# A change to a kernel

A Trainium2 kernel in raw Bass. Each change is traced through the code before it is run; then its result is given, and at the end why.

## The inputs

From the reference program:

~~~python
D_MODEL = 1024
BATCH = 1
SEQ = 1024
DEPTH = 1
CHUNK = 64
D_MIX = D_MODEL
RET_WIDTH = D_MIX // 2
RET_HEADS = 4
RET_DK = RET_WIDTH // RET_HEADS
RET_DV = RET_WIDTH // RET_HEADS
ROPE_BASE = 10000.0
GLA_WIDTH = D_MIX - RET_WIDTH
GLA_HEADS = 4
GLA_KEY_WIDTH = GLA_WIDTH // 2
GLA_DK = GLA_KEY_WIDTH // GLA_HEADS
GLA_DV = GLA_WIDTH // GLA_HEADS
GLA_GATE_RANK = 16
GLA_GATE_TAU = 16.0
D_FF = 4 * D_MODEL
LN_EPS = 1e-5
DEEPNORM_ALPHA = (2.0 * DEPTH) ** 0.25
DEEPNORM_BETA = (8.0 * DEPTH) ** -0.25
IN_SPLITS = (RET_WIDTH, RET_WIDTH, RET_WIDTH, RET_WIDTH,
             GLA_KEY_WIDTH, GLA_KEY_WIDTH, GLA_WIDTH, GLA_WIDTH, GLA_GATE_RANK)
D_IN_PROJ = sum(IN_SPLITS)
VALUE_SLOTS = (2, 6)
_first_inputs = first_inputs
_narrow_inputs = first_inputs
MEM_LEN = 256
D_MIX_2 = D_MODEL
SSD_WIDTH = D_MIX_2 // 2
SSD_HEAD_DIM = 64
SSD_HEADS = SSD_WIDTH // SSD_HEAD_DIM
SSD_GROUPS = 2
SSD_HEADS_PER_GROUP = SSD_HEADS // SSD_GROUPS
SSD_STATE = 128
SSD_CONV = 4
def setup_inputs(seed=0):
    out = dict(first_inputs(seed))
    for name, value in second_inputs(seed + 1).items():
        if name != "x":
            out[name + "_2"] = value
    return out
def setup_inputs(seed=0):
    import zlib
    import numpy as np
    out = dict(_drawn_inputs(seed))
    spreads = {}
    factors = {}
    for name, (base, spread) in spreads.items():
        noise = np.random.default_rng([zlib.crc32(name.encode()), seed]).standard_normal(out[name].shape)
        drawn = base * np.exp(spread * noise) if base else spread * noise
        out[name] = jnp.asarray(drawn.astype(out[name].dtype))
    for name, factor in factors.items():
        out[name] = (out[name] * factor).astype(out[name].dtype)
    return out
~~~

## The kernel

This version passes the check below. Parts that the changes do not touch are left out, as marked.

~~~python
from contextlib import ExitStack
import numpy as np
import concourse.bass as bass
from concourse import mybir
P = 128
SEQ = 1024
D = 1024
TT = SEQ // P
KT = D // P
HALF = 512
CHUNK = 64
EPS = 1e-5
# ... lines 13 to 45 left out
MIX2.update(dt=[(1536, 8)], s5rg=[(1544, 512)], rgg=[(2056, 256)])
# ... lines 47 to 61 left out
def shape_constants():
    f = np.float32
    pos = np.arange(SEQ, dtype=f)
    inv = (1.0 / (f(10000.0) ** np.linspace(0.0, 1.0, 64, dtype=f))).astype(f)
    ang = (pos[None, :] * inv[:, None]).astype(f).astype(np.float64)
    rope = np.empty((P, 2, SEQ), f)
# ... lines 68 to 84 left out
    iota1 = np.ones((P, 1), f) * (np.arange(SEQ, dtype=f))[None, :]
    return {"k_rope": rope, "k_ret": ret, "k_gla": gla, "k_base": base, "k_decay": k_decay, "k_iota": iota1,
            "block_decay": [float(np.exp(lg[h] * P)) for h in range(4)]}
def program(nc, I, out, block_decay):
    ctx = ExitStack()
    with ctx:
# ... lines 91 to 95 left out
        XT = sb("XT", [P, 2, KT, SEQ], F16)
        Hf = sb("Hf", [P, 8192])
        H = Hf[:, :].bitcast(F16).rearrange("p (l k n) -> p l k n", l=2, k=KT)
        WS = sb("WS", [P, 2, 2048])
        WB = sb("WB", [P, 2, 2, 4096], F16)
        S = sb("S", [P, 15, 1024])
# ... lines 102 to 122 left out
        tmp_full = sem("tmp_full")
# ... lines 124 to 137 left out
        silu_c = sem("silu_c")
        modc_ready = sem("modc_ready")
        par_in = {n: sem(f"par_{n}") for n in ("ret", "gla", "ln1", "ln2", "rg", "s5", "iota", "ln1_2", "ln2_2", "ln3_2")}
        rows_ready = sem("rows_ready")
        mix_a = sem("mix_a")
        mix_v = sem("mix_v")
        stored = sem("stored")
        last_rows = sem("last_rows")
        w_out, w_ff1, w_ff2 = (I[k][0] for k in ("w_out", "w_ff1", "w_ff2"))
        w_out2, w1_2, w2_2 = (I[k][0] for k in ("w_out_2", "mlp_w1_2", "mlp_w2_2"))
        w_ada = I["w_ada"].rearrange("p (c j n) -> p c j n", c=12, j=8)
        def by_k(w):
            return w.rearrange("(k p) n -> p k n", p=P)
        NF = 4096 // HALF
        def wide(c, n=HALF):
            return WB[:, c % 2, :, 0:8 * n].rearrange("p l (k n) -> p l k n", k=8)
        def deep(c):
            return WB[:, c % 2, :, :].rearrange("p l (k n) -> p l k n", k=4)
        def rank_pair(hf, l):
            return WB[:, 0, 0, hf * 128:(hf + 1) * 128].rearrange("p (k l n) -> p k l n", k=4, l=2)[:, :, l, :]
        names = ["glr"] + [f"ret{h}" for h in range(4)]
        for pr in range(2):
            names += [f"gg{pr}", f"gla{pr}"]
        names += ["out0", "out1"]
        C = {n: i for i, n in enumerate(names)}
        C["mlp1"] = len(names)
        C["end1"] = C["mlp1"] + 2 * NF
        names2 = ["z", "ssd0", "dt", "wk0", "wk1", "ssd1", "wv0", "wv1", "s5rg", "rgg", "o2_0", "o2_1",
                  "wq0", "wq1", "wo0", "wo1"]
        for i, n in enumerate(names2):
            C[n] = C["end1"] + i
        C["mlp2"] = C["end1"] + len(names2)
        N_CHUNKS = C["mlp2"] + 2 * NF
        N_ENGINES = 3
        def unit(mem, i, n=1):
            return mem[:, i:i + n, :].rearrange("p a n -> p (a n)")
        RU = {n: unit(S, i) for n, i in dict(qr=0, kr=1, qh=2, kh=3, sw=4, cos=5, sin=6, v=7, g0=10).items()}
        RU.update({n: unit(R, i) for n, i in dict(qd=0, kn=1, a=2, rs=3, on=4, g1=5).items()})
        RU["sw"], RU["swk"] = unit(S, 4), unit(R, 6)
        RU["mask"] = lambda h: S[:, 11, h * P:(h + 1) * P]
        RU["qdec"] = lambda h: S[:, 11, (4 + h) * P:(5 + h) * P]
        GU = {n: unit(S, i) for n, i in dict(q=0, k=1, b=2, bm=3, glr=8, kn=10).items()}
        GU.update({n: unit(R, i) for n, i in dict(eb=0, ebl=1, p1=2, p2=3, e1=4, e2=5).items()})
        GU.update(v=unit(S, 4, 2), gg=unit(R, 6, 2), on=unit(R, 4, 2), gw=S[:, 11, 512:768],
                  masks=S[:, 11, 0:512].rearrange("p (a n) -> p a n", a=4),
                  a=unit(S, 0, 4).rearrange("p (h t f n) -> p h t f n", h=2, t=TT, f=2),
                  st=unit(S, 6, 2).rearrange("p (c n) -> p c n", n=P))
        ret_units, gla_units = RU, GU
        def ret_wide(h):
            return 6 + 9 * h
        def gla_wide(pr):
            return 47 + 15 * pr
        LATE_JOBS = (4, 16, 25, 34, 43, 55, 56, 57)
        ADA = [Hf[:, q * 2048:(q + 1) * 2048] for q in range(4)]
        ADA += [XT[:, :, :, :].rearrange("p l k n -> p (l k n)").bitcast(F32)[:, q * 2048:(q + 1) * 2048]
                for q in (1, 3)] + [unit(S, 0, 2), unit(S, 2, 2)]
        ADA_CHUNK = (0, 2, 1, 3)
        QUADS = [(0, 0), (0, 1), (4, 0), (4, 1)]
        LATE = [Hf[:, 2048:4096], Hf[:, 6144:8192]]
        LATE_SUM = LATE[0][:, 0:HALF]
        GATE_ROWS = {0: (9, 0), 1: (9, 1), 6: (12, 0), 7: (12, 1)}
        def mod_columns(chunk):
            v = {0: 0, 1: 1, 3: 2, 4: 3}[chunk // 2]
            return MODC[:, v, 4 * (chunk % 2):4 * (chunk % 2) + 4], col("b_mod", 8 * v + 4 * (chunk % 2), 4)
        def ret_side(h, what, g):
            return 16 + 10 * h + {"sc": 0, "kt": 2, "u": 4, "o": 6, "mt": 8}[what] + g
        def gla_side(pr):
            return 56 + 24 * pr
        WIDE = {"out": 70}
        SIDE = {"out": 104, "mlp1": 120}
        PIECES = {"mlp1": 128, "o2": 156, "wo": 188}
        def mv_ret(h, what):
            return 3 * h + {"rot": 1, "states": 2, "gated": 3}[what]
        def mv_gla(pr, what):
            return 12 + 4 * pr + {"sums": 1, "scaled": 2, "states": 3, "gated": 4}[what]
        def ma_gla(pr, i):
            return 2 * pr + i + 1
        def ret_v_jobs(h):
            return range(ret_wide(h) + 5, ret_wide(h) + 9)
        def ret_qk_jobs(h):
            at = ret_wide(h)
            return (at + 1 if h == 0 else at, at + 2, at + 3, at + 4)
        def need_wide(eng, j):
            eng.wait_ge(evac[j % 4], j // 4 + 1)
        def need_wide_all(eng, jobs):
            for j in jobs:
                need_wide(eng, j)
        def need_side(eng, k):
            eng.wait_ge(evac[4 + k % 4], k // 4 + 1)
        def need_side_done(eng, k):
            eng.wait_ge(side_done, k + 1)
        XU = XT[:, :, :, :].rearrange("p l k n -> p (l k n)").bitcast(F32).rearrange("p (a n) -> p a n", a=8)
        YZ = unit(S, 0, 4).rearrange("p (t n) -> p t n", t=TT)
        SSD_T = [S[:, 4 + f, :] for f in range(4)]
        XDT = unit(S, 4, 2).rearrange("p (t n) -> p t n", t=TT)
        XN = unit(S, 8, 2).rearrange("p (t n) -> p t n", t=TT)
        BN = S[:, 10, :]
        RAW = [S[:, 11, :], S[:, 12, :]]
        WT = [S[:, 11, i * HALF:(i + 1) * HALF] for i in range(2)]
        PREV = [S[:, 12, i * 256:(i + 1) * 256] for i in range(2)]
        XD = [S[:, 12, 512 + i * 256:768 + i * 256] for i in range(2)]
        LA = [Hf[:, 7168 + i * HALF:7168 + (i + 1) * HALF] for i in range(2)]
        DT = Hf[:, 3584:3648].rearrange("p (t h) -> p t h", t=TT)
        ADT = Hf[:, 3648:3712].rearrange("p (t h) -> p t h", t=TT)
# ... lines 242 to 321 left out
        s5_rows = sem("s5_rows")
# ... lines 323 to 328 left out
        S5_Y = [S[:, 2, :], S[:, 4, :]]
# ... lines 330 to 335 left out
        PAIRS = SEQ // 2
        half = lambda x, i, n=PAIRS: x[:, i * PAIRS:i * PAIRS + n]
        by_parity = lambda x: x.rearrange("p (c a) -> p a c", a=2)
        SB5 = dict(cos=[half(S[:, 14, :], 0), Hf[:, 6144:6656]], sin=[half(S[:, 14, :], 1), Hf[:, 6656:7168]],
                   iota=half(S[:, 13, :], 0), ph=half(S[:, 13, :], 1), turns=Hf[:, 2304:2816],
                   gre=[half(S[:, 7, :], i) for i in range(2)], gim=[half(S[:, 8, :], i) for i in range(2)],
                   part=half(S[:, 9, :], 0), cross=half(S[:, 9, :], 1),
# ... lines 343 to 348 left out
        def _(sp):
# ... lines 350 to 358 left out
            def load_late(i):
                for hf in range(2):
                    sp.wait_ge(*((late_used, 3) if i == 7 and hf == 0 else (job_done, LATE_JOBS[i - 1] + 1)))
                    sp.dma_start(LATE[hf].rearrange("p (j n) -> p j n", j=4),
                                 w_ada[:, 4 + i, 4 * hf:4 * hf + 4, :]).then_inc(late_in[hf], 16)
            def stage(c, hf, parts):
                sp.wait_ge(w_stage_free, 2 * c + hf + 1)
                for k, (dst, src) in enumerate(parts):
                    d = sp.dma_start(dst, src)
                    d.then_inc(w_loaded[hf], 16)
            def wide_chunk(c, pieces):
                width = sum(n for _, _, n in pieces)
                for hf in range(2):
                    dst = WS[:, hf, 0:4 * width].rearrange("p (k n) -> p k n", k=4)
                    at, parts = 0, []
                    for src, first, n in pieces:
                        parts.append((dst[:, :, at:at + n], by_k(src)[:, 4 * hf:4 * hf + 4, first:first + n]))
                        at += n
                    stage(c, hf, parts)
# ... lines 378 to 439 left out
        def _(pool):
            pool.sem_inc(w_stage_free, 2)
            def split(slot, hi_done, parts=1):
                n = 2048 // parts
                for hf in range(2):
                    pool.wait_ge(w_hi, hi_done + hf)
                    for i in range(parts):
# ... lines 447 to 451 left out
            def gate_columns(c, n):
                need_wide(pool, LATE_JOBS[n])
# ... lines 454 to 466 left out
            def split_narrow(c, width):
                n = 4 * width
                for hf in range(2):
                    pool.wait_ge(w_hi, 2 * c + 1 + hf)
                    hi, lo = (rank_pair(hf, 0), rank_pair(hf, 1)) if c == C["glr"] else (
                        WB[:, c % 2, l, hf * n:(hf + 1) * n] for l in range(2))
                    pool.tensor_tensor(lo, WS[:, hf, 0:n], hi, ALU.subtract).then_inc(w_stage_free, 1)
# ... lines 474 to 495 left out
            while c < N_CHUNKS:
                if c in (C["mlp1"], C["mlp2"]):
# ... lines 498 to 505 left out
                    if gated:
                        split(c % 2, 2 * (c + 14) + 1)
                        need_wide(pool, LATE_JOBS[6])
                        need_wide(pool, LATE_JOBS[7])
# ... lines 510 to 533 left out
        def _(pe):
# ... lines 535 to 586 left out
            def late_job(i):
                assert J[0] == LATE_JOBS[i], (i, J)
                vector_job(lambda hf: LATE[hf], lambda hf: (late_in[hf], 16 * (i + 1)), late_used)
            def late_total(i):
                assert J[0] == LATE_JOBS[i], (i, J)
# ... lines 592 to 624 left out
            late_job(0)
# ... lines 626 to 704 left out
                                mm = pe.matmul(PS[:, b, u * P:(u + 1) * P], RU["kn"][:, n:n + P],
                                               RU["v"][:, n:n + P], start=True, stop=True, skip_group_check=True)
                            side_end(mm)
                    if j == 4:
                        for g in range(2):
                            b = side_bank()
                            if g == 0:
                                pe.wait_ge(mix_v, mv_ret(h, "states"))
                            for u in range(4):
                                n = (4 * g + u) * P
                                mm = pe.matmul(PS[:, b, u * P:(u + 1) * P], RU["a"][:, n:n + P],
                                               RU["v"][:, n:n + P], start=True, stop=(4 * g + u == 0),
                                               skip_group_check=True)
                                if 4 * g + u:
                                    mm = pe.matmul(PS[:, b, u * P:(u + 1) * P], RU["qd"][:, n:n + P],
                                                   RU["rs"][:, n:n + P], start=False, stop=True,
                                                   skip_group_check=True)
                            side_end(mm)
                    if j == 7:
                        if h < 3:
                            chunk_used()
                        if h == 3:
                            pe.wait_ge(w_split, C["gla0"] + 1)
                            for jj in range(4):
                                project_job(wide(C["gla0"]), jj)
                        pe.wait_ge(mix_v, mv_ret(h, "gated"))
                        for g in range(2):
                            b = side_bank()
                            for u in range(4):
                                n = (4 * g + u) * P
                                mm = pe.transpose(PS[:, b, u * P:(u + 1) * P], RU["on"][:, n:n + P], IDENT)
                            side_end(mm)
            reads_done()
            GU = gla_units
            def early_out(pr, t):
                if pr == 1:
                    early_rows(C["out0"], H, t, pieces + 12)
            for pr in range(2):
                pe.wait_ge(w_split, C[f"gla{pr}"] + 1)
                W = wide(C[f"gla{pr}"])
                if pr == 0:
                    project_job(W, 4)
                pe.wait_ge(par_in["gla"], 48)
                for hf in range(2):
                    b = side_bank()
                    side_end(pe.matmul(PS[:, b, :], GU["gw"][0:32, pr * P:(pr + 1) * P],
                                       GU["glr"][0:32, hf * HALF:(hf + 1) * HALF], start=True, stop=True))
                for j in range(5 * (pr == 0), 8):
                    project_job(W, j)
                chunk_used()
                v_jobs = range(J[0] - 4, J[0])
                if pr == 0:
                    late_job(5)
                v3 = GU["v"].rearrange("p (t n) -> p t n", t=TT)
                early_out(pr, 0)
                pe.wait_ge(mix_v, mv_gla(pr, "scaled"))
                for g in range(2):
                    b = side_bank()
                    for u in range(4):
                        n = (4 * g + u) * P
                        mm = pe.transpose(PS[:, b, u * P:(u + 1) * P], GU["ebl"][:, n:n + P], IDENT)
                    side_end(mm)
                for j in range(TT):
                    b = side_bank()
                    hh, r = j % 2, slice(64 * (j % 2), 64 * (j % 2) + 64)
                    for u in range(2):
                        t = 2 * (j // 2) + u
                        for f, (ks, qs) in enumerate((("e2", "p1"), ("e1", "p2"))):
                            at = (2 * u + f) * P
                            mm = pe.matmul(PS[:, b, at:at + P], GU[ks][r, t * P:(t + 1) * P],
                                           GU[qs][r, t * P:(t + 1) * P], start=True, stop=True,
                                           skip_group_check=True)
                    side_end(mm)
                need_wide_all(pe, v_jobs)
                for g in range(4):
                    b = side_bank()
                    if g == 0:
                        need_side(pe, K[0] - 10)
                        need_side(pe, K[0] - 9)
                    for u in range(4):
                        c = 8 * (g // 2) + 2 * u + g % 2
                        r, t = slice(64 * (c % 2), 64 * (c % 2) + 64), c // 2
                        for hh in range(2):
                            mm = pe.matmul(PS[64 * hh:64 * hh + 64, b, u * P:(u + 1) * P],
                                           GU["kn"][r, t * P + 64 * hh:t * P + 64 * hh + 64],
                                           v3[r, t, hh * P:(hh + 1) * P], start=True, stop=True,
                                           skip_group_check=True)
                    side_end(mm)
                if pr == 0:
                    late_job(6)
                    late_job(7)
                early_out(pr, 1)
                early_out(pr, 2)
                for g in range(4):
                    b = side_bank()
                    if g == 0:
                        pe.wait_ge(mix_v, mv_gla(pr, "states"))
                    for u in range(4):
                        t = 4 * (g % 2) + u
                        for hh in (g // 2,):
                            at = u * P
                            for f in range(2):
                                mm = pe.matmul(PS[:, b, at:at + P], GU["a"][:, hh, t, f, :],
                                               v3[:, t, hh * P:(hh + 1) * P], start=(f == 0), stop=False,
                                               skip_group_check=True)
                            for cc in range(2):
                                c = 2 * t + cc
                                if c == 0:
                                    continue
                                r = slice(64 * hh, 64 * hh + 64)
                                mm = pe.matmul(PS[64 * cc:64 * cc + 64, b, at:at + P],
                                               GU["eb"][r, c * 64:c * 64 + 64], GU["st"][r, c, :],
                                               start=False, stop=True, skip_group_check=True)
                    side_end(mm)
                early_out(pr, 3)
                if pr == 0:
                    pe.wait_ge(w_split, C["gg1"] + 1)
                    for j in range(4):
                        gate_job(1, j)
                    chunk_used()
                pe.wait_ge(mix_v, mv_gla(pr, "gated"))
                on3 = GU["on"].rearrange("p (t n) -> p t n", t=TT)
                for hh in range(2):
                    for hf in range(2):
                        transpose_rows(lambda t: on3[:, t, :], 4 * hf, hh)
            reads_done()
            pieces += 8 + 8
            def rows_gemm(A, ks, t, cols, W):
                b = wide_bank()
                mm = gemm(PS[:, b, 0:cols[1] - cols[0]], lambda k: hilo(A, ks[k], t * P, (t + 1) * P),
                          lambda k: hilo(W, ks[k], *cols), len(ks))
                mm.then_inc(job_done, 1)
                J[0] += 1
            def transpose_half(hf, src):
                for k in range(KT):
                    transpose_rows(src, 4 * hf, k)
            def out_projection(c0, A, src, ks=range(KT), started=False):
                for n, t in OUT_ORDER:
                    if t in (0, 4):
                        pe.wait_ge(w_split, c0 + n + 1)
                    if c0 == C["o2_0"] and n == 0 and t in (0, 4):
                        pe.wait_ge(s5_rows, 1 + t // 4)
# ... lines 847 to 869 left out
            out_projection(C["out0"], H, lambda t: S[:, 2 + t % 4, :], started=True)
            pieces += 16
            def mlp(c0, src, last, rest_at):
# ... lines 873 to 878 left out
                def down_job(W, j, par):
                    t, n = j // 2, j % 2
                    b = wide_bank()
                    gemm(PS[:, b, :], lambda k: (H[:, 0, 4 * par + k, t * P:(t + 1) * P],
                                                 H[:, 1, 4 * par + k, t * P:(t + 1) * P]),
# ... lines 884 to 1071 left out
            def s5_inputs(j):
                tile = slice(j * P, (j + 1) * P)
# ... lines 1074 to 1078 left out
            for n in range(2):
                pe.wait_ge(w_split, C[f"o2_{n}"] + 1)
                for t in range(TT):
# ... lines 1082 to 1086 left out
                    rows_gemm(H, range(4), t, (0, HALF), wide(C[f"o2_{n}"]))
            glu = S[:, 12, 512:1024].rearrange("p (k e) -> p k e", k=2)
            def glu_gate(f, hf, k):
                b = 4 + (SIDE["glu"] + 2 * f + hf) % 4
                return pe.matmul(PS[:, b, :], glu[:, k, f * P:(f + 1) * P], half(S5_Y[k], hf),
                                 start=(k == 0), stop=(k == 1), skip_group_check=True)
            for jj in range(8):
                tile = slice(jj * P, (jj + 1) * P)
# ... lines 1095 to 1110 left out
                if jj == 0:
                    pe.wait_ge(s5_bt_in, 16)
                    b = side_bank()
                    for g in range(8):
                        t = slice(g * P, (g + 1) * P)
# ... lines 1116 to 1143 left out
            out_projection(C["o2_0"], H, lambda t: R[:, t, :], range(4, 8))
# ... lines 1145 to 1160 left out
            def between(h, q):
# ... lines 1162 to 1172 left out
                else:
                    early_rows(C["wo0"], H, q, pieces + 12)
# ... lines 1175 to 1214 left out
            out_projection(C["wo0"], H, lambda t: R[:, t, :], started=True)
# ... lines 1216 to 1218 left out
        def _(act):
# ... lines 1220 to 1275 left out
            def load_late(i):
                for hf in range(2):
                    if i:
                        act.wait_ge(*((late_used, 1) if i == 1 and hf == 0 else (job_done, LATE_JOBS[i - 1] + 1)))
# ... lines 1280 to 1314 left out
            for h in range(-1, 4):
                nxt = h < 3
                if nxt:
                    if h >= 0:
                        act.wait_ge(mix_v, mv_ret(h, "rot"))
                    for j in range(4):
# ... lines 1321 to 1332 left out
                        c = slice((j % 2) * HALF, (j % 2 + 1) * HALF)
# ... lines 1334 to 1371 left out
            def queries_keys():
                for j in range(4):
                    b = wide_in()
                    dst = GU["q"] if j < 2 else GU["k"]
                    act.activation(dst[:, (j % 2) * HALF:(j % 2 + 1) * HALF], PS[:, b, :], ACT.Copy,
                                   scale=(0.125 if j < 2 else 1.0) * UNSCALE).then_inc(evac[b], 1)
            GU = gla_units
            queries_keys()
            barrier(2)
            act.dma_start(S[:, 11, 0:512].rearrange("p (a b n) -> p a b n", a=2, b=2),
                          I["k_gla"]).then_inc(par_in["gla"], 16)
            for l in range(2):
                act.dma_start(S[16 * l:16 * l + 16, 11, 512:768], I["gla_gate_w"][0]).then_inc(par_in["gla"], 16)
            def load_x(hf):
                t = slice(4 * hf, 4 * hf + 4)
                act.dma_start(R[:, t, :], I["x"][0].rearrange("(t p) f -> p t f", p=P)[:, t, :]).then_inc(x_in[hf], 16)
            GU = gla_units
            v3 = GU["v"].rearrange("p (t n) -> p t n", t=TT)
            for pr in range(2):
                k0 = gla_side(pr)
                if pr == 1:
                    act.wait_ge(mix_v, mv_gla(0, "gated"))
                    gates(0)
                K[0] = k0
                for hf in range(2):
                    b = side_in()
                    z = GU["e1"][:, hf * HALF:(hf + 1) * HALF]
                    act.activation(z, PS[:, b, :], ACT.Identity, bias=col("gate_b", pr)).then_inc(evac[b], 1)
                act.drain()
                act.activation(GU["e2"], GU["e1"], ACT.Abs)
                act.drain()
                act.activation(GU["e2"], GU["e2"], ACT.Exp, scale=-1.0)
                act.drain()
                act.activation(GU["e2"], GU["e2"], ACT.Ln, bias=1.0).then_inc(mix_a, 1)
                if pr == 1:
                    round_chunk(C["out0"])
                    queries_keys()
                def values(j):
                    b = wide_in()
                    act.activation(v3[:, 2 * j:2 * j + 2, :], PS[:, b, :].rearrange("p (t n) -> p t n", t=2),
                                   ACT.Copy, scale=UNSCALE).then_inc(evac[b], 1)
                for j in range(3):
                    values(j)
                act.wait_ge(mix_v, mv_gla(pr, "sums"))
                act.activation(GU["e1"], GU["bm"], ACT.Exp, scale=1 / 16)
                act.activation(GU["e2"], GU["bm"], ACT.Exp, scale=-1 / 16)
                act.activation(GU["eb"], GU["b"], ACT.Exp, scale=1 / 16)
                act.activation(GU["ebl"], GU["ebl"], ACT.Exp, scale=1 / 16)
                b3 = GU["b"].rearrange("p (c n) -> p c n", n=CHUNK)
                act.activation(SM[:, 16:32].rearrange("p (c n) -> p c n", n=1), b3[:, :, 63:64], ACT.Exp,
                               scale=1 / 16).then_inc(mix_a, 1)
                values(3)
                if pr == 0:
                    J[0] += 3
                for g in range(2):
                    b = side_in()
                    act.activation(GU["kn"][:, g * HALF:(g + 1) * HALF], PS[:, b, :],
                                   ACT.Copy).then_inc(evac[b], 1)
                round_chunk(C[("gla1", "out1")[pr]])
                root(8)
                root(8)
                if pr == 1:
                    need_side_done(act, k0 + 19)
                    load_x(0)
                K[0] = k0 + 20
                for hh in range(2):
                    for hf in range(2):
                        b = side_in()
                        to_tmp(PS[:, b, :], ACT.Copy, col("gla_norm", 2 * pr + hh)).then_inc(tmp_full, 1)
            barrier(3)
            def columns_half(scale, bias):
                for k in range(KT):
                    b = side_in()
                    to_tmp(PS[:, b, :], ACT.Identity, scale(k), bias(k)).then_inc(tmp_full, 1)
            def load_rows(name, w, bias, at=0):
                act.dma_start(S[:, at, :], w.to_broadcast([P, D])).then_inc(par_in[name], 16)
                act.dma_start(S[:, at + 1, :], bias.to_broadcast([P, D])).then_inc(par_in[name], 16)
            def norm_tail(roots, scale, bias, first, early=False, second=True):
                if early:
                    round_chunk(first)
                for t in range(TT):
                    for _ in range(roots):
                        root_at(t)
                    normalise(S[:, 2 + t % 4, :] if roots == 2 else R[:, t, :], t)
                    if not early and t in (2, 3):
                        round_part(first, t - 2)
                    if t == 3:
                        columns_half(scale, bias)
                columns_half(scale, bias)
                if second:
                    round_chunk(first + 1)
            K[0] = SIDE["out"]
            load_x(1)
            load_rows("ln1", I["ln1_w"], I["ln1_b"])
            J[0] += 16
            norm_tail(2, lambda k: MODC[:, 3, k:k + 1], lambda k: MODC[:, 2, k:k + 1], C["mlp1"],
                      second=False)
            def mlp(c0, name, lnw, lnb, last):
                def hidden(extra_j, extra_q, setup=None, first=False):
                    for i in range(8):
                        if first and i == 4:
                            round_chunk(c0 + 1)
                        j = J[0]
                        J[0] += 1
                        if setup is not None:
# ... lines 1477 to 1709 left out
            act.activation(S5_Y[0], S5_Y[0], ACT.Gelu_apprx_tanh).then_inc(s5_gelu, 1)
            for a in range(2):
                act.wait_ge(s5_y, 3 + a)
                act.activation(half(S5_Y[1], a), half(S5_Y[1], a), ACT.Gelu_apprx_tanh).then_inc(s5_gelu, 1)
# ... lines 1714 to 1780 left out
        def _(dve):
# ... lines 1782 to 1795 left out
            def split_piece(bank, hi, lo, extra=0):
# ... lines 1797 to 1799 left out
                dve.tensor_copy(hi, TMP[:, q % 4, :]).then_inc(evac[bank], 1)
                dve.drain()
                dve.tensor_tensor(lo, TMP[:, q % 4, :], hi, ALU.subtract).then_inc(piece_done, 1)
# ... lines 1803 to 1805 left out
            def inv_root(n, eps, at=None):
                c = slice(0, n) if at is None else slice(at, at + 1)
# ... lines 1808 to 1871 left out
            def late_evac(i):
                J[0] = LATE_JOBS[i]
                if i in GATE_ROWS:
                    dve.wait_ge(gate_b_in, 32)
                    unit_, hf = GATE_ROWS[i]
                    b = wide_in()
                    row = S[:, unit_, hf * HALF:(hf + 1) * HALF]
                    dve.tensor_tensor(row, PS[:, b, :], row, ALU.add).then_inc(evac[b], 1)
                elif i <= 4:
                    mod_evac(4 + i)
                else:
                    mod_diagonal(4 + i)
# ... lines 1884 to 1899 left out
            def quad(q):
                k0, hf = QUADS[q]
                c = slice(hf * HALF, (hf + 1) * HALF)
# ... lines 1903 to 1948 left out
            late_evac(0)
            rotate(0)
            late_sum(1)
            for h in range(4):
# ... lines 1953 to 1963 left out
                late_evac(h + 1)
# ... lines 1965 to 1996 left out
                for g in range(2):
                    b = 4 + ret_side(h, "mt", g) % 4
                    split_piece(b, H[:, 0, h, g * HALF:(g + 1) * HALF], H[:, 1, h, g * HALF:(g + 1) * HALF])
# ... lines 2000 to 2002 left out
            chunks = lambda x: x.rearrange("p (c n) -> p c n", n=CHUNK)
            for pr in range(2):
                k0 = gla_side(pr)
                dve.wait_ge(mix_a, ma_gla(pr, 0))
                dve.scalar_tensor_tensor(GU["e1"], GU["e1"], 0.0, GU["e2"], ALU.min, ALU.subtract)
                dve.drain()
                for c in range(16):
                    cc = slice(c * CHUNK, (c + 1) * CHUNK)
                    dve.tensor_tensor_scan(GU["b"][:, cc], ONES[:, 0:CHUNK], GU["e1"][:, cc], 0.0,
                                           ALU.mult, ALU.add)
                dve.drain()
                b3 = chunks(GU["b"])
                dve.tensor_tensor(chunks(GU["bm"]), b3, b3[:, :, 31:32].to_broadcast([P, 16, CHUNK]), ALU.subtract)
                dve.tensor_tensor(chunks(GU["ebl"]), b3[:, :, 63:64].to_broadcast([P, 16, CHUNK]), b3, ALU.subtract)
                dve.drain()
                dve.tensor_scalar(GU["bm"], GU["bm"], 16 * 43.0, -16 * 43.0, ALU.min, ALU.max)
                dve.drain().then_inc(mix_v, 1)
                dve.wait_ge(mix_a, ma_gla(pr, 1))
                for jj in range(4):
                    need_wide(dve, gla_wide(pr) + jj)
                dve.tensor_tensor(GU["p1"], GU["q"], GU["e1"], ALU.mult)
                dve.tensor_tensor(GU["p2"], GU["q"], GU["e2"], ALU.mult)
                dve.drain()
                dve.tensor_tensor(GU["e1"], GU["k"], GU["e1"], ALU.mult)
                dve.tensor_tensor(GU["e2"], GU["k"], GU["e2"], ALU.mult)
                dve.tensor_tensor(GU["eb"], GU["q"], GU["eb"], ALU.mult)
                dve.tensor_tensor(GU["ebl"], GU["k"], GU["ebl"], ALU.mult)
                dve.drain().then_inc(mix_v, 1)
                K[0] = k0 + 4
                for j in range(TT):
                    b = side_in()
                    dst = GU["a"][:, j % 2, 2 * (j // 2):2 * (j // 2) + 2, :, :]
                    dve.tensor_tensor(dst.rearrange("p t f n -> p (t f) n"),
                                      PS[:, b, :].rearrange("p (a n) -> p a n", a=4),
                                      GU["masks"], ALU.mult).then_inc(evac[b], 1)
                for g in range(2):
                    banks = (side_in(), side_in())
                    for u in range(8):
                        c = 8 * g + u
                        b = banks[u % 2]
                        src = PS[:, b, (u // 2) * P:(u // 2 + 1) * P]
                        if c == 15:
                            break
                        if c == 0:
                            last = dve.tensor_copy(GU["st"][:, 1, :], src)
                        else:
                            dve.drain()
                            last = dve.scalar_tensor_tensor(GU["st"][:, c + 1, :], GU["st"][:, c, :],
                                                            SM[:, 16 + c:17 + c], src, ALU.mult, ALU.add)
                    dve.drain().then_inc(evac[banks[0]], 1)
                    dve.sem_inc(evac[banks[1]], 1)
                dve.drain().then_inc(mix_v, 1)
                if pr == 0:
                    for i in (5, 6, 7):
                        late_evac(i)
                for i in range(2):
                    b0 = side_in()
                    b1 = side_in()
                    src = lambda x: PS[:, (b0, b1)[x // 4], (x % 4) * P:(x % 4 + 1) * P]
                    head_norm(8, src, lambda x: GU["on"][:, x * 256 + i * P:x * 256 + (i + 1) * P], None, False)
                    dve.drain().then_inc(evac[b0], 1)
                    dve.sem_inc(evac[b1], 1)
                dve.tensor_tensor(GU["on"], GU["on"], GU["gg"], ALU.mult)
                dve.drain().then_inc(mix_v, 1)
                for hh in range(2):
                    for hf in range(2):
                        b = 4 + K[0] % 4
                        K[0] += 1
                        split_piece(b, H[:, 0, 4 + 2 * pr + hh, hf * HALF:(hf + 1) * HALF],
                                    H[:, 1, 4 + 2 * pr + hh, hf * HALF:(hf + 1) * HALF])
            barrier(3)
            def scale_rows(at=0):
                for i in range(at, at + 2):
                    dve.tensor_scalar(S[:, i, :], S[:, i, :], ALPHA, None, ALU.mult)
                return dve.drain()
            def hand_over(t):
                dve.scalar_tensor_tensor(SM[:, 40 + t:41 + t], MV[:, t, 0:1], -1.0, SD[:, 2, t:t + 1],
                                         ALU.mult, ALU.mult)
                dve.drain().then_inc(norm_ready, 1)
            def norm_rows(t, eps, plain=True):
                stats(R[:, t, :], t, D)
                dve.drain()
                inv_root(1, eps, at=t)
                if plain:
                    return hand_over(t)
                dve.scalar_tensor_tensor(R[:, t, :], R[:, t, :], MV[:, t, 0:1], S[:, 0, :], ALU.subtract, ALU.mult)
                dve.drain()
                return dve.scalar_tensor_tensor(R[:, t, :], R[:, t, :], SD[:, 2, t:t + 1], S[:, 1, :], ALU.mult,
                                                ALU.add)
            def last_norm(t):
                if t == 0:
                    dve.wait_ge(par_in["ln3_2"], 32)
                stats(R[:, t, :], t, D)
                dve.drain()
                dve.tensor_scalar(SD[:, 0, t:t + 1], MV[:, t, 1:2], EPS, None, ALU.add).then_inc(var_ready, 1)
                NS[0] += 1
                dve.scalar_tensor_tensor(R[:, t, :], R[:, t, :], MV[:, t, 0:1], S[:, 0, :], ALU.subtract, ALU.mult)
                dve.wait_ge(sd_ready, NS[0])
                dve.reciprocal(SD[:, 2, t:t + 1], SD[:, 1, t:t + 1])
                if t < TT - 1:
                    dve.drain().then_inc(norm_ready, 1)
                    return
                dve.drain()
                dve.scalar_tensor_tensor(R[:, t, :], R[:, t, :], SD[:, 2, t:t + 1], S[:, 1, :], ALU.mult, ALU.add)
                dve.drain().then_inc(last_rows, 1)
            def wide_job(at, n, t):
                j = at + OUT_ORDER.index((n, t))
# ... lines 2110 to 2153 left out
            def mlp(gate, par, last):
                def hidden(par_, extra_q, setup=None):
                    for j in range(8):
# ... lines 2157 to 2159 left out
                        split_piece(bank, H[:, 0, 4 * par_ + f, hf * HALF:(hf + 1) * HALF],
                                    H[:, 1, 4 * par_ + f, hf * HALF:(hf + 1) * HALF], extra_q)
# ... lines 2162 to 2327 left out
            def convolve(dst, raw, weight, bias, signal=None, at=0, end=SEQ):
# ... lines 2329 to 2338 left out
            for g in range(2):
                for f in range(4):
# ... lines 2341 to 2350 left out
                    else:
                        convolve(SSD_T[f], RAW[n % 2], weight, bias, conv_half, 0, HALF)
                        need_wide(dve, ssd_wide(g, f) + 1)
                        convolve(SSD_T[f], RAW[n % 2], weight, bias, conv_done, HALF, SEQ)
# ... lines 2355 to 2358 left out
                hs = slice(4 * g, 4 * g + 4)
# ... lines 2360 to 2432 left out
            for hf in range(2):
                for k in range(4):
                    split_piece(4 + (SIDE["ssdT"] + 4 * hf + k) % 4, H[:, 0, k, hf * HALF:(hf + 1) * HALF],
                                H[:, 1, k, hf * HALF:(hf + 1) * HALF])
# ... lines 2437 to 2482 left out
            dve.tensor_scalar(H[:, 0, 6:8, :], S[:, 2:4, :], M_SCALE, None, ALU.mult)
            dve.drain()
            dve.scalar_tensor_tensor(H[:, 1, 6:8, :], S[:, 2:4, :], M_SCALE, H[:, 0, 6:8, :], ALU.mult,
                                     ALU.subtract)
            dve.drain().then_inc(rg_v, 1)
            early_out(4)
            for x in (B["h"][0], B["h"][1], B["sin_re"], B["cos_im"]):
                dve.memset(x[:, 0:1], 0.0)
            def s5_out(f):
                for a in range(2):
                    b = wide_in()
                    dve.scalar_tensor_tensor(half(S5_Y[f], a), half(S[:, f, :], a), col("s5_d", f), PS[:, b, :],
                                             ALU.mult, ALU.add).then_inc(evac[b], 1)
                    dve.drain().then_inc(s5_y, 1)
            for j in range(8):
                cos, sin, gre, gim = (B[n][j % 2] for n in ("cos", "sin", "gre", "gim"))
                rho = RHO2[:, j:j + 1].to_broadcast([P, PAIRS])
                banks = [4 + s5_side(j, i) % 4 for i in range(2)]
                dve.wait_ge(s5_a, 3 + j)
                need_side_done(dve, s5_side(j, 1))
                dve.tensor_tensor(gre, PS[:, banks[0], :], cos, ALU.mult).then_inc(s5_turned, 1)
                if j >= 2:
                    dve.wait_ge(s5_im, j - 1)
                dve.tensor_tensor(gim, PS[:, banks[1], :], sin, ALU.mult)
                dve.tensor_tensor(B["part"], PS[:, banks[0], :], sin, ALU.mult).then_inc(evac[banks[0]], 1)
                dve.tensor_tensor(B["cross"], PS[:, banks[1], :], cos, ALU.mult).then_inc(evac[banks[1]], 1)
                dve.drain()
                dve.tensor_tensor(gre, gre, gim, ALU.add)
                if j < 7:
                    whole_turns(j + 1)
                dve.drain()
                dve.tensor_tensor_scan(gre, rho, gre, 0.0, ALU.mult, ALU.add)
                dve.drain().then_inc(s5_g, 1)
                dve.tensor_tensor(gim, B["cross"], B["part"], ALU.subtract)
                dve.drain()
                dve.tensor_tensor_scan(gim, rho, gim, 0.0, ALU.mult, ALU.add)
                dve.drain().then_inc(s5_g, 1)
                if j >= 2:
                    dve.wait_ge(s5_c, j - 1)
                h = B["h"][j % 2][:, 1:]
                dve.tensor_tensor(h, cos, gre, ALU.mult)
                dve.tensor_tensor(B["part"], sin, gim, ALU.mult)
                dve.drain()
                dve.tensor_tensor(h, h, B["part"], ALU.subtract)
                dve.drain().then_inc(s5_v, 1)
                if j < 2:
                    early_out(2)
                if j == 5:
                    s5_out(0)
            s5_out(1)
            for f in range(2):
                for hf in range(2):
                    need_side(dve, SIDE["glu"] + 2 * f + hf)
                dve.tensor_tensor(S5_Y[f], S5_Y[f], S[:, 10 + f, :], ALU.mult)
                dve.drain()
                for part in range(1 + f):
                    n = SEQ // 2 // (1 + f)
                    c = slice(part * n, (part + 1) * n)
                    y = S5_Y[f].rearrange("p (a c) -> p c a", a=2)[:, c, :]
                    hi, lo = (H[:, l, 4 + f, :].rearrange("p (c a) -> p c a", a=2)[:, c, :] for l in range(2))
                    dve.tensor_scalar(hi, y, M_SCALE, None, ALU.mult)
                    dve.drain()
                    dve.scalar_tensor_tensor(lo, y, M_SCALE, hi, ALU.mult, ALU.subtract)
                    if f == 1:
                        dve.drain().then_inc(s5_rows, 1)
            barrier(5)
            def out_rows(par, scale):
                if par == "ln2_2":
                    dve.wait_ge(res_ready, 16)
                at = J[0]
                for t in range(4):
                    dve.drain()
                    gated_add(wide_job(at, 0, t), t, 0, None, False, scale)
                dve.wait_ge(par_in[par], 32)
                scale_rows().then_inc(ln_rows, 1)
                for t in range(TT):
                    dve.drain()
                    gated_add(wide_job(at, 1, t), t, 1, None, False, scale)
                    dve.drain()
                    norm_rows(t, EPS)
                    for u in late_adds.get(t, ()):
                        dve.drain()
                        gated_add(wide_job(at, 0, u), u, 0, None, False, scale)
                    if t == 3:
                        columns_half(0, XT)
                columns_half(1, XT)
                J[0] += 2 * TT
            K[0] = SIDE["o2"]
            J[0] = WIDE["o2"]
            out_rows("ln1_2", M_SCALE)
            for h in range(4):
                def maxima(q):
                    K[0] = att_side(h, "s", q)
                    b = side_in()
                    m = 64 + 16 * (q % 2)
                    dve.tensor_reduce(SM[:, m:m + 2], PS[:, b, :].rearrange("p (u m) -> p u m", u=2), AX.X, ALU.max)
                    dve.drain()
                    dve.tensor_scalar(SM[:, m + 2:m + 4], SM[:, m:m + 2], -1.0, None,
                                      ALU.mult).then_inc(att_v, 1)
                for q in range(4):
                    maxima(q)
                    m = 64 + 16 * (q % 2)
                    dve.wait_ge(att_a, 4 * h + q + 1)
                    dve.reciprocal(SM[:, m + 6:m + 8], SM[:, m + 4:m + 6])
                    dve.drain()
                    for u in range(2):
                        pr = PR[q % 2][:, u * MEM:(u + 1) * MEM]
                        dve.tensor_scalar(pr, pr, SM[:, m + 6 + u:m + 7 + u], None, ALU.mult)
                    dve.drain().then_inc(att_v, 1)
                for i in range(4):
                    b = 4 + att_side(h, "o", i) % 4
                    d, hf = i // 2, i % 2
                    split_piece(b, H[:, 0, 2 * h + d, hf * HALF:(hf + 1) * HALF],
                                H[:, 1, 2 * h + d, hf * HALF:(hf + 1) * HALF])
            K[0] = SIDE["wo"]
            J[0] = WIDE["wo"]
            out_rows("ln2_2", O_SCALE)
            mlp(None, "ln3_2", True)
def packed(x):
# ... lines 2602 to 2609 left out
    parts = {
# ... lines 2611 to 2620 left out
    for n in ("ln2_w", "ln2_b", "ln1_g_2", "ln1_b_2", "ln2_g_2", "ln2_b_2"):
        parts[n] = columns(x[n])
    b_ada = np.asarray(x["b_ada"], np.float32)[0].reshape(6, D)
    parts["b_mod"] = columns(b_ada[[0, 1, 3, 4]])
    out = np.empty((P, NCOLS), np.float32)
    for name, (at, n) in COLS.items():
        out[:, at:at + n] = parts[name]
# ... lines 2628 to 2660 left out
def kernel(**inputs):
# ... lines 2662 to 2665 left out
    I = {n: nc.dram_tensor(f"in_{n}", a.shape, F32, kind="ExternalInput").ap() for n, a in arrays.items()}
    out = nc.dram_tensor("out_0", (1, SEQ, D), F32, kind="ExternalOutput").ap()
# ... lines 2668 to 2670 left out
~~~

## The check

Each version is built for the chip and then run in the instruction-level simulator with its race detector on. The run must end, and the outputs must be finite and agree with the reference within bounds. A version can fail by a data race, a semaphore race, a deadlock, NaN or inf, wrong values, a read of memory that it has not written, or a refusal by the build. The simulator fills memory that was never written with NaN and refuses most reads of bytes that still belong to an earlier tile. The race detector takes semaphore waits and drains, with what follows from them, as order. Queue order serves between TensorE's matmuls and transposes, except in the row-tile case below; on another engine it does not order a compute instruction's write after an earlier compute instruction's read, whatever the distance. It also counts as data races, when nothing orders them, two engines on one PSUM bank and 32-partition quadrant, reads included; two matmuls from different row tiles of one tiling mode into one bank and quadrant; and two Pool instructions in which different Q7 cores both read or both write the same 16 partitions, the cores being counted from each operand's start partition. A wait on an engine's compute instruction covers its earlier compute instructions. Most reads of SBUF or PSUM bytes last written under another tensor's name are refused, padding included.

## Change 1, to the kernel above

~~~diff
--- before.py
+++ after.py
@@ -186,8 +186,8 @@
         def ret_wide(h):
             return 6 + 9 * h
         def gla_wide(pr):
-            return 47 + 15 * pr
-        LATE_JOBS = (4, 16, 25, 34, 43, 55, 56, 57)
+            return 47 + 14 * pr
+        LATE_JOBS = (4, 16, 25, 34, 43, 55, 56, 69)
         ADA = [Hf[:, q * 2048:(q + 1) * 2048] for q in range(4)]
         ADA += [XT[:, :, :, :].rearrange("p l k n -> p (l k n)").bitcast(F32)[:, q * 2048:(q + 1) * 2048]
                 for q in (1, 3)] + [unit(S, 0, 2), unit(S, 2, 2)]
@@ -753,8 +753,7 @@
                     project_job(W, j)
                 chunk_used()
                 v_jobs = range(J[0] - 4, J[0])
-                if pr == 0:
-                    late_job(5)
+                late_job((5, 7)[pr])
                 v3 = GU["v"].rearrange("p (t n) -> p t n", t=TT)
                 early_out(pr, 0)
                 pe.wait_ge(mix_v, mv_gla(pr, "scaled"))
@@ -792,7 +791,6 @@
                     side_end(mm)
                 if pr == 0:
                     late_job(6)
-                    late_job(7)
                 early_out(pr, 1)
                 early_out(pr, 2)
                 for g in range(4):
@@ -1421,8 +1419,7 @@
                 act.activation(SM[:, 16:32].rearrange("p (c n) -> p c n", n=1), b3[:, :, 63:64], ACT.Exp,
                                scale=1 / 16).then_inc(mix_a, 1)
                 values(3)
-                if pr == 0:
-                    J[0] += 3
+                J[0] += (2, 1)[pr]
                 for g in range(2):
                     b = side_in()
                     act.activation(GU["kn"][:, g * HALF:(g + 1) * HALF], PS[:, b, :],
@@ -2052,9 +2049,8 @@
                     dve.drain().then_inc(evac[banks[0]], 1)
                     dve.sem_inc(evac[banks[1]], 1)
                 dve.drain().then_inc(mix_v, 1)
-                if pr == 0:
-                    for i in (5, 6, 7):
-                        late_evac(i)
+                for i in ((5, 6), (7,))[pr]:
+                    late_evac(i)
                 for i in range(2):
                     b0 = side_in()
                     b1 = side_in()
~~~

### Trace

1. Hunks, in diff order.
 - `gla_wide(pr)` goes from `47 + 15 * pr` to `47 + 14 * pr`: wide job numbers, PSUM banks 0 to 3, semaphores `evac[0..3]`.
 - `LATE_JOBS[7]` goes from 57 to 69: touches the waits built from `job_done`, `need_wide`, and the assert in `late_job`.
 - PE: `late_job((5, 7)[pr])` after each pair's eight projection jobs. It reads `LATE[0]`, `LATE[1]`, and waits on `late_in`.
 - PE: `late_job(7)` is removed from pair 0, after the state matmuls.
 - ACT: `J[0] += 3` for pair 0 becomes +2 for pair 0 and +1 for pair 1.
 - DVE: `late_evac` runs 5, 6 in pair 0 and 7 in pair 1, writing `S[:, 12, 512:1024]` for 7.

2. Job numbering on PE. Pair 0 projections take 47..54, late 5 takes 55 and late 6 takes 56. The four `gate_job(1, j)` take 57..60. Pair 1 projections take 61..68, and late 7 takes 69. The next job is 70, which equals `WIDE = {"out": 70}`. The assert `J[0] == LATE_JOBS[i]` holds for 55, 56 and 69. `gla_wide(1) = 61` agrees with the first pair 1 projection.

3. ACT numbering. After pair 0's `values(3)` J is 55; +2 gives 57. Gates take 57..60, `queries_keys()` 61..64, `values` 65..68, and +1 gives 70. This matches PE. `gates` itself is left out, but four gate jobs fit between 57 and 61.

4. DVE numbering. `late_evac` sets `J[0] = LATE_JOBS[i]`, so job 69 uses bank 69 % 4 = 1. `need_wide(dve, gla_wide(pr) + jj)` in pair 1 waits for 61..64, the q and k jobs. That is correct.

5. Does a wide bank wait lock up? Job 69 is in bank 1 after job 65, which ACT evacuates in `values(0)`, before its wait on `mv_gla(1, "sums")`. DVE evacuates 69 after pair 1's "states" increment. PE issues job 69 before it waits for "scaled", so DVE finds it done. If early row 3 takes job 73 in bank 1, it needs 69 evacuated. `early_out(pr, 3)` stands after the matmuls that already wait for "states", and DVE then goes straight to `late_evac(7)`. No cycle appears. The body of `early_rows` is left out, but its calls stand in that order.

6. Pool's `need_wide(pool, LATE_JOBS[7])` becomes a wait for job 69, `evac[1] >= 18`. It sits in the gated MLP branch, after these jobs, so the count is reached.

7. The load for late 7. In the printed SP function, `sp.wait_ge(*((late_used, 3) if i == 7 and hf == 0 else (job_done, LATE_JOBS[i - 1] + 1)))` gives `late_used >= 3` for half 0 and `job_done >= 57` for half 1. `vector_job` calls with `late_used` are late 0, 5, 6, 7, so 3 is met by late 6. The diff does not change these waits: late 7's data is still fetched in pair 0, as soon as late 6 has read its own.

8. Which bytes is `LATE`? `LATE = [Hf[:, 2048:4096], Hf[:, 6144:8192]]`. `H` is the same `Hf` viewed as F16 `[p, l=2, k=8, n=1024]`; one k block is 1024 halves, or 512 fp32 words. `H[:, 0, k, :]` is words 512k..512k+511, and `H[:, 1, k, :]` is 4096+512k onward. So `LATE[0]` is exactly `H[:, 0, 4:8, :]` and `LATE[1]` is exactly `H[:, 1, 4:8, :]`.

9. Who writes `H[:, :, 4:8]` meanwhile? At the end of each DVE pair, `split_piece(b, H[:, 0, 4 + 2 * pr + hh, ...], H[:, 1, 4 + 2 * pr + hh, ...])`. For pr = 0, hh = 0 and 1 write k = 4 and 5: words 2048..3071 and 6144..7167. That is the first half of each late buffer.

10. Before the change, what separated the two? PE waited for `late_in[hf]` at 16 * 8 and ran job 57. DVE waited for job 57 in `late_evac(7)` during pair 0, before its pair 0 `split_piece` writes. So DMA write, PE read and DVE write were chained.

11. After the change, pair 0's DVE runs `late_evac(5)`, `late_evac(6)`, the head norm, then the four `split_piece` calls. The chain reaches job 56 only. The DMA into `LATE[0]` is issued on `late_used >= 3` and the one into `LATE[1]` on `job_done >= 57`. Could another wait carry the DMA's completion to DVE? Its completion increments `late_in[hf]`, and the reader at count 128 is `late_job(7)`, now at job 69 in pair 1. In pair 0, `split_piece` depends on `tmp_full` from ACT, which depends on PE's transposes, which depend on "gated" from DVE. The Trainium skill, on DMA, says that only the full completion count shows the data has landed, and that DMAs are not ordered by queue. In the printed lines, the DMA writes and the DVE writes to k = 4, 5 therefore have nothing between them.

12. Could the load instead come wholly after those writes? SP waits for job 56 and its first half, not for `piece_done`. No printed line orders it after DVE. Either way the content is bad: if the DMA lands first, DVE overwrites half the `w_ada` data before job 69 reads it; if it lands last, it destroys the pair 0 mixer rows that `early_rows(C["out0"], H, ...)` and `out_projection(C["out0"], H, ...)` read.

13. Second consequence: job 69 reads words 2048..3071 as fp32 when they may hold pairs of fp16 values. The gate half row in `S[:, 12, 512:1024]` would then be wrong, or large enough to disturb the output. This arises later than the conflicting writes.

14. Other places. DVE's pair 1 writes to k = 6, 7 come after `late_evac(7)`, hence after job 69's reads; those are ordered. The write to `S[:, 12, 512:1024]` uses unit 12, and the GLA units in `S` are 0 to 8, 10 and 11, so moving it to pair 1 overlaps none of them. `late_evac` keeps its `gate_b_in` wait.

15. Weighing. Numbering and banks are consistent, and no deadlock shows. The lifetime of the late buffers breaks: late 7's data now has to survive pair 0's output writes into the same bytes. The unordered DMA and DVE writes in pair 0 should be met first, as a data race; wrong values would be next in line if that pair escaped the detector.

Verdict before the run: it fails with a data race (chance of passing: 3 in 100).

### Result

The version failed with a data race.

~~~text
RaceCondition: Single-core race (core 0)
READ(Hf) without proper synchronization with prior op WRITE(Hf) which is DVE instruction #436, but this READ is only synchronized with DVE instructions through #434.
Prior Instruction I-17725 : DVE TensorCopy wait:S[tmp_full]>=27 out=[dt.float16@Hf_set+5120:[[16384, 128], [1, 512]]] in=[dt.float32@S_set+14336:[[15360, 128], [1, 512]]]  update:S[evac6]++1
Current Instruction I-3723 :  PE Matmult out=[dt.float32@PS_set+512:[[4096, 128], [1, 512]]] in=[dt.float32@Hf_set+2560:[[8192, 128], [1, 512]], dt.float32@SM_set+1:[[88, 128], [0, 128]]] start_tensor_calc=False stop_tensor_calc=False tile_size=(128, 128) tile_position=(0, 0) 
~~~

## Trying a fix

Steps 9 to 13 found this fault: DVE #436 writes `Hf` half-word 5120, word 2560, block k = 5; job 69's PE read starts at 2560, synchronized only through #434. Late 7 needs other bytes; `XT`, spent after job 68, has room, loaded by ACT lest SP stall.

~~~diff
--- before.py
+++ after.py
@@ -360,6 +360,7 @@
                 for hf in range(2):
                     sp.wait_ge(*((late_used, 3) if i == 7 and hf == 0 else (job_done, LATE_JOBS[i - 1] + 1)))
-                    sp.dma_start(LATE[hf].rearrange("p (j n) -> p j n", j=4),
-                                 w_ada[:, 4 + i, 4 * hf:4 * hf + 4, :]).then_inc(late_in[hf], 16)
+                    if i < 7:
+                        sp.dma_start(LATE[hf].rearrange("p (j n) -> p j n", j=4),
+                                     w_ada[:, 4 + i, 4 * hf:4 * hf + 4, :]).then_inc(late_in[hf], 16)
             def stage(c, hf, parts):
                 sp.wait_ge(w_stage_free, 2 * c + hf + 1)
@@ -587,5 +588,6 @@
             def late_job(i):
                 assert J[0] == LATE_JOBS[i], (i, J)
-                vector_job(lambda hf: LATE[hf], lambda hf: (late_in[hf], 16 * (i + 1)), late_used)
+                vector_job(lambda hf: ADA[4 + hf] if i == 7 else LATE[hf],
+                           lambda hf: (late_in[hf], 16 * (i + 1)), late_used)
             def late_total(i):
                 assert J[0] == LATE_JOBS[i], (i, J)
@@ -1411,4 +1413,9 @@
                 for j in range(3):
                     values(j)
+                if pr == 1:
+                    act.wait_ge(job_done, LATE_JOBS[7])
+                    for hf in range(2):
+                        act.dma_start(ADA[4 + hf].rearrange("p (j n) -> p j n", j=4),
+                                      w_ada[:, 11, 4 * hf:4 * hf + 4, :]).then_inc(late_in[hf], 16)
                 act.wait_ge(mix_v, mv_gla(pr, "sums"))
                 act.activation(GU["e1"], GU["bm"], ACT.Exp, scale=1 / 16)
~~~

`job_done` at 69 puts the load after every projection's read of `XT`, and `late_in` at 128 puts job 69 after the load. DVE's `late_evac(7)` and the barrier precede likely later writes of `XT`. The eight increments per `late_in` remain. ACT has evacuated job 64 before it waits, so job 68 can finish and no cycle appears. The main risk is a left-out reader of `XT` after job 68, which looks unlikely. Chance of passing: 82 in 100.

The patched version passed the check.

The run confirms that late 7's operand can pass through `XT` at job 69; it was not made on a chip. The patch cures the fault and keeps the move to pair 1. It gives up the fetch during pair 0: the load starts after job 68, and job 69 waits for it. That `XT` is free then was guessed from left-out lines. "starts at 2560" fits the named matmul; job 69's read starts at 2048.

## Why change 1 failed

The rule, from the code and the message: a buffer's last read must be ordered before its bytes' next owner writes. Before the change, `late_evac(7)` in pair 0 made DVE wait for job 57 ahead of the `split_piece` calls on k = 4 and 5.

A chip would be harmed (not run): DVE destroys `w_ada` data that job 69 still needs. Adding a wait alone would not help. A load held until after those writes destroys the rows. If DVE holds the writes until job 69, PE stops before job 61, because pair 1's first side products need the banks that those `split_piece` calls free.

The trace in hindsight. The forecast of a data race was right, by the true cause: steps 8 to 10 and 12 decided it, matching the late buffers to k = 4 and 5.

Step 15 is false in "The unordered DMA and DVE writes in pair 0 should be met first": the pair reported is a DVE write and job 69's PE read, which step 13 put later. Its "wrong values would be next in line" is false too: the reported pair is a data race of its own, whether or not the DMA pair is one. The message does not name the DMA pair, and "nothing between them" in step 11 rests on left-out lines of SP and ACT.

The numbers hold on recount: 55, 56, 57..60, 61..68, 69, 70; bank 1; `evac[1] >= 18`; words 2048..3071 and 6144..7167. The patched version keeps this numbering and passed. The printed waits on `job_done` for the loads read `LATE_JOBS[i - 1]`, which for the last load is entry 6, and step 7 rightly finds them unchanged. Steps 3 and 5 rest on the left-out bodies of `gates` and `early_rows`. Step 13's wrong row goes with the same fault, and the patched version's outputs agree with the reference.

To carry over. When a read is moved later in a kernel that reuses its buffer, check that the next writer of those bytes is still ordered after the moved read. Where the reuse goes through another view, convert both views to the same units first.
